# A change to a kernel

A Trainium2 kernel in raw Bass. Each change is traced through the code before it is run; then its result is given, and at the end why.

## The inputs

From the reference program:

~~~python
D_MODEL = 2048
BATCH = 1
SEQ = 512
DEPTH = 2
CHUNK = 64
Q_BLOCK = 2 * CHUNK
N_A = (DEPTH + 1) // 2
N_B = DEPTH - N_A
D_RNN = 5 * D_MODEL // 4
LRU_BLOCKS = 10
LRU_BW = D_RNN // LRU_BLOCKS
CONV_W = 4
LRU_C = 8.0
N_HEADS = 16
HEAD_DIM = 128
D_ATTN = N_HEADS * HEAD_DIM
EPS = 1e-6
kernel_name = "hawk_stickbreak_yoco_trunk"
_drawn_inputs = setup_inputs
def setup_inputs(seed: int = 0) -> dict:
    key = jax.random.key(seed)
    ks = jax.random.split(key, 20)
    def nrm(k, shape, scale):
        return jax.random.normal(k, shape, jnp.float32) * scale
    x = nrm(ks[0], (BATCH, SEQ, D_MODEL), 1.0)
    a_norm = 1.0 + nrm(ks[1], (N_A, D_MODEL), 0.01)
    a_w_in = nrm(ks[2], (N_A, D_MODEL, 2 * D_RNN), D_MODEL ** -0.5)
    a_conv_w = nrm(ks[3], (N_A, CONV_W, D_RNN), CONV_W ** -0.5)
    a_conv_b = nrm(ks[4], (N_A, D_RNN), 0.01)
    a_w_r = nrm(ks[5], (N_A, LRU_BLOCKS, LRU_BW, LRU_BW), LRU_BW ** -0.5)
    a_b_r = nrm(ks[6], (N_A, D_RNN), 0.01)
    a_w_i = nrm(ks[7], (N_A, LRU_BLOCKS, LRU_BW, LRU_BW), LRU_BW ** -0.5)
    a_b_i = nrm(ks[8], (N_A, D_RNN), 0.01)
    u = jax.random.uniform(ks[9], (N_A, D_RNN), jnp.float32, minval=0.9, maxval=0.999)
    a_root = u ** (1.0 / LRU_C)
    a_lambda = jnp.log(a_root) - jnp.log1p(-a_root)
    a_w_out = nrm(ks[10], (N_A, D_RNN, D_MODEL), D_RNN ** -0.5)
    kv_norm = 1.0 + nrm(ks[11], (D_MODEL,), 0.01)
    w_kv = nrm(ks[12], (D_MODEL, 2 * D_ATTN), D_MODEL ** -0.5)
    b_norm = 1.0 + nrm(ks[13], (N_B, D_MODEL), 0.01)
    b_w_in = nrm(ks[14], (N_B, D_MODEL, 2 * D_ATTN), D_MODEL ** -0.5)
    b_w_out = nrm(ks[15], (N_B, D_ATTN, D_MODEL), D_ATTN ** -0.5)
    final_norm = 1.0 + nrm(ks[16], (D_MODEL,), 0.01)
    return {
        "x": x, "a_norm": a_norm, "a_w_in": a_w_in, "a_conv_w": a_conv_w,
        "a_conv_b": a_conv_b, "a_w_r": a_w_r, "a_b_r": a_b_r, "a_w_i": a_w_i,
        "a_b_i": a_b_i, "a_lambda": a_lambda, "a_w_out": a_w_out,
        "kv_norm": kv_norm, "w_kv": w_kv, "b_norm": b_norm, "b_w_in": b_w_in,
        "b_w_out": b_w_out, "final_norm": final_norm,
    }
def setup_inputs(seed=0):
    import zlib
    import numpy as np
    out = dict(_drawn_inputs(seed))
    spreads = {}
    factors = {'a_norm': 8.0,
     'a_b_r': 8.0,
     'a_b_i': 8.0,
     'kv_norm': 8.0,
     'b_norm': 8.0,
     'final_norm': 5.808}
    for name, (base, spread) in spreads.items():
        noise = np.random.default_rng([zlib.crc32(name.encode()), seed]).standard_normal(out[name].shape)
        drawn = base * np.exp(spread * noise) if base else spread * noise
        out[name] = __import__('jax').numpy.asarray(drawn.astype(out[name].dtype))
    for name, factor in factors.items():
        out[name] = (out[name] * factor).astype(out[name].dtype)
    return out
~~~

## The kernel

This version passes the check below. Parts that the changes do not touch are left out, as marked.

~~~python
from contextlib import ExitStack
from itertools import count
import concourse.bass as bass
from concourse import mybir
F32 = mybir.dt.float32
F32R = mybir.dt.float32r
ACT = mybir.ActivationFunctionType
ALU = mybir.AluOpType
AX = mybir.AxisListType
P = 128
S = 512
D = 2048
# ... lines 13 to 17 left out
PAIRS = HEADS // 2
# ... lines 19 to 22 left out
RING = 4
AHEAD = 12
LOOK = AHEAD - RING
TURN = 10
N1, N2, N3 = 36, 20, 24
# ... lines 28 to 31 left out
U4 = U3 + N3 * PAIRS
# ... lines 33 to 82 left out
def build(nc, x, a_norm, a_w_in, a_conv_w, a_conv_b, a_w_r, a_b_r, a_w_i, a_b_i, a_lambda, a_w_out,
          kv_norm, w_kv, b_norm, b_w_in, b_w_out, final_norm, out):
    with ExitStack() as ctx:
# ... lines 86 to 157 left out
        with ExitStack() as mem34:
            oa_hi = sb("oa_hi", [P, 2, PAIRS, 256], F32R, mem34)
            oa_lo = sb("oa_lo", [P, 2, PAIRS, 256], F32R, mem34)
            ost = sb("ost", [P, 2, 6, 256], F32, mem34)
# ... lines 162 to 169 left out
            with ExitStack() as mem3:
# ... lines 171 to 177 left out
                kf = sb("kf", [P, 2, S], F32, mem3)
# ... lines 179 to 277 left out
        o_f = sem("o_f")
        o_hi_ready = sem("o_hi_ready")
        o_lo_ready = sem("o_lo_ready")
# ... lines 281 to 287 left out
        ost_copied = sem("ost_copied")
        s2o_raw = sem("s2o_raw")
        s2o_hi = sem("s2o_hi")
        s2o_lo = sem("s2o_lo")
        so_step = sem("so_step")
        o_out = sem("o_out")
# ... lines 294 to 318 left out
        def f(ap):
            return ap.bitcast(F32)
# ... lines 321 to 346 left out
        def out_steps(q):
            k = q + AHEAD - N3
            if k < RING - 1:
                return [k]
            if k < RING:
                return list(range(k, VRING))
            return [2 * k - RING + VRING - RING, 2 * k - RING + VRING - RING + 1]
# ... lines 354 to 369 left out
        def _(sp):
# ... lines 371 to 378 left out
            def at(col, width=256):
                return bass.ds(col if isinstance(col, int) else sp.snap(col), width)
# ... lines 381 to 468 left out
            def operand_load(q):
# ... lines 470 to 473 left out
                elif slot < RING:
# ... lines 475 to 508 left out
            def o_store(p, half):
                sp.wait_ge(o_lo_ready, p * 2 + 3)
                dst = o_scratch[at(p, 1), :, :].rearrange("n p c -> (n p) c")
                sp.dma_start(dst, ost[:, half, 0:5, :].rearrange("p a c -> p (a c)")).then_inc(o_out, 16)
            def weights3(it, half, first=False):
                p = half if first else it * 2 + half
                for j in range(N3):
                    if first and half == 0 and j < RING:
                        sp.wait_ge(op_lo, VOPS - RING + j + 1)
                    load(src3(p, j), j, False, p * N3 + (U3 + j))
# ... lines 519 to 523 left out
                    elif j == V_LOAD:
# ... lines 525 to 527 left out
                    if j == W_OUT[1] - N3 and not (first and half == 0):
# ... lines 529 to 542 left out
            def out_load(q):
# ... lines 544 to 547 left out
                elif slot < RING:
# ... lines 549 to 559 left out
            for q in range(VOPS):
# ... lines 561 to 565 left out
                if q == 10:
                    sp.wait_ge(w_used, U4)
                    sp.wait_ge(o_out, 32 + 16 * (PAIRS - 1))
# ... lines 569 to 576 left out
                if q == 24:
                    sp.wait_ge(s2o_lo, PAIRS)
# ... lines 579 to 581 left out
                    sp.wait_ge(o_out, 32 + 16 * PAIRS)
# ... lines 583 to 592 left out
        def _(pe):
# ... lines 594 to 696 left out
            def value_product(q):
                g, i, name = operand(q)
                if name == "p1":
# ... lines 700 to 703 left out
                    elif i == 0:
# ... lines 705 to 750 left out
            def proj3(it, half, j):
                u = it * (2 * N3) + (U3 + N3 * half + j)
                unit_t(j, u, bank3(half, j % N3), x_hi, x_lo, 2 * (j % 8), KD)
# ... lines 754 to 773 left out
            def values(it, half, h):
                pe.wait_ge(wt_lo_ready, it * 12 + (6 * half + 3 * h + 3))
                pe.wait_ge(v_lo_ready, it * 2 + (half + 1))
                if h == 1:
                    pe.wait_ge(o_f, it * 4 + (2 * half + 1))
# ... lines 779 to 783 left out
            def pair_rest(it, half, next_unit):
                for j in range(TURN, N3 + TURN):
# ... lines 786 to 797 left out
                    if j < N3:
                        proj3(it, half, j)
                    else:
                        next_unit(j - N3)
            for j in range(TURN):
                proj3(0, 0, j)
            with pe.Fori(0, B3 - 1) as it:
                pair_rest(it, 0, lambda j: proj3(it, 1, j))
                pair_rest(it, 1, lambda j: proj3(it, 0, 2 * N3 + j))
            O_LEFT = {"p6": (oa_hi, oa_lo, 0), "p1": (oa_hi, oa_lo, 1)}
            O_PART = {"p7": 0, "p5": 1, "p2": 2, "p4": 3, "p3": 4}
            O_BANK = {"p1": (0, 1), "p2": (0, 1), "p6": (2, 3), "p7": (4, 5), "p4": (4, 5), "p5": (6, 7), "p3": (6, 7)}
            def out_product(q):
                g, i, name = out_operand(q)
                if name == "p1":
                    if g == 0:
                        pe.wait_ge(o_lo_ready, 1 + 2 * i + 1)
                    elif i == 0:
                        pe.wait_ge(c11o_ready, 2 * g)
                if name == "p6":
                    if g == 0:
                        pe.wait_ge(s2o_lo, i + 1)
# ... lines 820 to 825 left out
                if i == 0:
# ... lines 827 to 830 left out
                    if name == "p5":
                        pe.wait_ge(o_f, 2 * PAIRS)
# ... lines 833 to 863 left out
        def _(act):
# ... lines 865 to 911 left out
            def work1(it, pos):
                b = 1 if pos >= 26 else 0
                rel = pos - 18 * b
# ... lines 915 to 922 left out
                if pos in range(18, 26) or pos in range(36, 44):
                    b = (pos - 18) // 18
                    rel = (pos - 18) % 18
                    t0 = it * 4 + 2 * b
                    if rel == 0:
                        act.wait_ge(w_used, it * N1 + (U1 + 18 * b + 18))
                        for m in range(2):
                            act.wait_ge(gate_ready, it * 4 + (2 * b + m + 1))
                            nc.scalar.activation(rbuf[:, m, :], ps[4 + m][:, :], ACT.Sigmoid,
                                                 bias=cT[:, bass.ds(t0 + (C_BR + m), 1)]).then_inc(ri_ready, 1)
                        for m in range(2):
                            nc.scalar.activation(ib[:, m, :], ps[6 + m][:, :], ACT.Sigmoid,
                                                 bias=cT[:, bass.ds(t0 + (C_BI + m), 1)]).then_inc(ri_ready, 1)
                    if rel == 1:
                        for m in range(2):
                            act.wait_ge(ri_ready, it * 8 + (4 * b + m + 1))
                            nc.scalar.activation(tbuf[:, m, :], rbuf[:, m, :], ACT.Tanh,
                                                 scale=c_pos[:, bass.ds(t0 + m, 1)])
                        for m in range(2):
                            nc.scalar.activation(abuf[:, m, :], rbuf[:, m, :], ACT.Exp,
                                                 scale=c_neg[:, bass.ds(t0 + m, 1)]).then_inc(a_ready, 1)
# ... lines 944 to 950 left out
                    if rel == 6:
                        for m in range(2):
                            act.wait_ge(y_ready, it * 4 + (2 * b + m + 1))
                            nc.scalar.copy(y_hi[:, bass.ds(t0 + m, 1), :],
                                           gate[:, m:m + 1, :]).then_inc(y_hi_ready, 1)
            def body1(it, last):
                for q in range(N1):
                    hi_at(1, N1, U1, it, last, q)
                    work1(it, q + LOOK)
# ... lines 960 to 962 left out
            def work2(it, pos):
                for b in range(2):
                    if pos == 10 * b + 11:
                        for m in range(2):
                            act.wait_ge(res_step, it * 8 + (4 * b + m + 3))
                            nc.scalar.copy(x_hi[:, bass.ds(it * 4 + (2 * b + m), 1), :],
# ... lines 969 to 977 left out
            def operand_hi(q):
# ... lines 979 to 983 left out
                elif q < VRING:
# ... lines 985 to 1010 left out
            def scale(t, h):
                one = v_f[:, t, 512 * h:512 * h + 512]
                return nc.scalar.activation(one, one, ACT.Identity, scale=rs_tok[:, t:t + 1]).then_inc(v_taken, 1)
# ... lines 1014 to 1049 left out
            def body2(it, last):
                for q in range(N2):
# ... lines 1052 to 1055 left out
                    if last and LOOK <= q < LOOK + 4:
                        value_step(q - LOOK)
                    work2(it, q + LOOK)
                    if q + LOOK == 14:
                        take_x1t(it, 0)
                    if q + LOOK == 24 and not last:
                        take_x1t(it, 1)
                    if last and q == LOOK + 4:
                        value_step(4)
                    if last and q == LOOK + 5:
# ... lines 1066 to 1097 left out
            def out_hi(it, half, h):
                act.wait_ge(o_f, it * 4 + (2 * half + h + 1))
                if h == 0:
                    nc.scalar.copy(oa_hi[:, 1, bass.ds(it * 2 + half, 1), :],
                                   kf[:, 0:1, 0:256]).then_inc(o_hi_ready, 1)
                else:
                    act.wait_ge(o_out, it * 32 + (16 * half + 16))
                    nc.scalar.copy(ost[:, half, 2:4, :].rearrange("p a c -> p (a c)"),
                                   kf[:, 1, :]).then_inc(ost_copied, 1)
            def sum_out_hi(it, half):
                act.wait_ge(s2o_raw, it * 2 + (half + 1))
                nc.scalar.copy(oa_hi[:, 0, bass.ds(it * 2 + half, 1), :], ost[:, half, 5:6, :]).then_inc(s2o_hi, 1)
            def work3(it, half, pos):
                for at, (dst, c) in ((8, (q_hi, 0)), (15, (k_hi, 2))):
                    if pos == at:
                        for m in range(2):
                            act.wait_ge(qk_f, it * 8 + (4 * half + c + m + 1))
                            nc.scalar.copy(dst[:, m, :], kf[:, m, :]).then_inc(qk_hi_ready, 1)
                if pos == 20:
                    act.wait_ge(v_in, it * 32 + (16 * half + 16))
                    nc.scalar.copy(v_hi[:, :, :], f(v_lo[:, :, :])).then_inc(v_hi_ready, 1)
                if pos in (17, 23):
                    sticks(it, half, pos // 23, (3, 2))
                if pos in (18, 24):
                    sticks(it, half, pos // 24, (0, 1))
                if pos == 24:
                    act.wait_ge(qk_lo_ready, it * 8 + (4 * half + 4))
                    for m in range(2):
                        act.wait_ge(g_taken, it * 4 + (2 * half + m + 1))
                        nc.scalar.activation(kf[:, m, :], sg[:, m, :], ACT.Sigmoid).then_inc(g_sig, 1)
                if pos in (21, 27):
                    turned_hi(it, half, pos // 27)
                if pos in (26, 30):
                    out_hi(it, half, pos // 30)
                if pos == 31:
                    sum_out_hi(it, half)
            def out_step(q):
                act.wait_ge(po_full[q % VRING], 16 * (q // VRING + 1))
                if q < RING:
                    act.wait_ge(w_used, U4 - RING + q + 1)
                elif q >= VRING:
                    act.wait_ge(po_used, q - VRING + 1)
                nc.scalar.activation(out_weights(q)[0], out_staged(q), ACT.Copy).then_inc(po_hi, 1)
                for at, parts, ready in ((OB_AT, slice(0, 2), ob_hi), (OY_AT, slice(2, 5), oy_hi)):
                    if q in at:
                        i = at[q]
                        act.wait_ge(or_in, 16 * (PAIRS - 1) if i < PAIRS - 1 else 16 * PAIRS)
                        if i >= 4:
                            act.wait_ge(s2o_lo, PAIRS)
                        nc.scalar.copy(or_hi(i)[:, parts, :], or_raw[:, i, parts, :]).then_inc(ready, 1)
                g, o = divmod(q, NO)
                if o == 2 * VP + AHEAD_V - 1:
                    act.wait_ge(po_used, OUT_OPERAND[g, VP - 1, "p6"] + 1)
                    if g == 0:
                        act.wait_ge(s2o_lo, PAIRS)
                    else:
                        act.wait_ge(u_added, 6 * g)
                        act.wait_ge(c12o_ready, 2 * g)
                        act.wait_ge(c21o_ready, 2 * g)
                    for t in range(2):
                        nc.scalar.copy(uo[:, t, :], ps[2 + t][:, :]).then_inc(p6o_taken, 1)
                if o == 4 * VP + AHEAD_V + 2:
                    squares(c22o_ready, g, 2, 2 * g + 1)
                if g and o == AHEAD_V + 2:
                    squares(c11o_ready, g - 1, 0, 2 * (g - 1))
                    squares(c21o_ready, g - 1, 2, 2 * (g - 1))
                if g and o == AHEAD_V + 5:
                    squares(c12o_ready, g - 1, 0, 2 * (g - 1) + 1)
# ... lines 1166 to 1176 left out
            def body3(it, last):
                for half in range(2):
                    end = last and half == 1
                    for q in range(N3):
                        if q + LOOK == 15:
                            work3(it, half, q + LOOK)
                        if not end or q + AHEAD < N3:
                            hi_at(3, 2 * N3, U3, it, last, N3 * half + q)
                        elif q == N3 - 1:
                            sum_out_hi(it, half)
                            for n in out_steps(q):
                                out_step(n)
                        else:
                            for n in out_steps(q):
                                out_step(n)
                        if q + LOOK != 15 and not (end and q == N3 - 1):
                            work3(it, half, q + LOOK)
# ... lines 1194 to 1196 left out
            for q in range(out_steps(N3 - 1)[-1] + 1, VOPS):
                out_step(q)
# ... lines 1199 to 1214 left out
        def _(dve):
# ... lines 1216 to 1220 left out
            def lo(phase, j, slot, u):
                dve.wait_ge(hi_ready, u + 1)
                col = gain_column(phase, j)
                if col is None:
                    nc.vector.tensor_tensor(w_lo[:, slot, :], stage[:, slot, :], f(w_hi[:, slot, :]),
                                            ALU.subtract).then_inc(lo_ready, 1)
                    return
                nc.vector.scalar_tensor_tensor(w_lo[:, slot, 0:256], stage[:, slot, 0:256], cT[:, col:col + 1],
                                               f(w_hi[:, slot, 0:256]), ALU.mult, ALU.subtract)
                nc.vector.scalar_tensor_tensor(w_lo[:, slot, 256:512], stage[:, slot, 256:512],
                                               cT[:, col + 1:col + 2], f(w_hi[:, slot, 256:512]),
                                               ALU.mult, ALU.subtract).then_inc(lo_ready, 1)
# ... lines 1233 to 1235 left out
            def rsqrt(total, mean, root, tmp, dst, nth, meanwhile=None):
                link(nc.vector.tensor_scalar(mean, total, 1.0 / D, EPS, ALU.mult, ALU.add))
# ... lines 1238 to 1243 left out
                link(nc.vector.tensor_scalar(tmp, tmp, -0.5, 1.5, ALU.mult, ALU.add))
# ... lines 1245 to 1254 left out
            def x_parts(a, b):
                for k in range(a, b):
                    dve.wait_ge(x_hi_ready, k + 1)
                    nc.vector.tensor_tensor(x_lo[:, k, :], ps[4 + k % 4][:, :], f(x_hi[:, k, :]),
                                            ALU.subtract).then_inc(x_lo_ready, 1)
# ... lines 1260 to 1267 left out
            for j in range(8):
# ... lines 1269 to 1271 left out
                if j == 3:
# ... lines 1273 to 1276 left out
                    nc.vector.scalar_tensor_tensor(absl, mx, 2.0, lm, ALU.mult, ALU.add).then_inc(lam_exp, 1)
            lo(1, 8, 8 % RING, U1 + 8)
            dve.wait_ge(x_turned, KD)
            for t in (2, 3):
                xs = xraw[:, t, D - 512:D]
                link(nc.vector.tensor_tensor_reduce(xs, xs, xs, 1.0, 0.0, ALU.mult, ALU.add, ss5[:, t, 3:4]))
            dve.wait_ge(ss_ready, 14)
            link(nc.vector.tensor_reduce(ss[:, :], ss5[:, :, 0:4], AX.X, ALU.add))
# ... lines 1285 to 1289 left out
            link(nc.vector.tensor_scalar(s, e, 2.0, None, ALU.add))
# ... lines 1291 to 1294 left out
            for term in LOG1P_TERMS:
                link(nc.vector.scalar_tensor_tensor(po, po, term, s2, ALU.add, ALU.mult))
            link(nc.vector.scalar_tensor_tensor(po, po, 1.0, s, ALU.add, ALU.mult))
            link(nc.vector.scalar_tensor_tensor(po, po, 2.0, mx, ALU.mult, ALU.add))
            nc.vector.tensor_scalar(c_pos[:, :], po, LRU_C, None, ALU.mult)
            link(nc.vector.tensor_scalar(c_neg[:, :], po, -LRU_C, None, ALU.mult))
            def work1(it, pos):
                for b in range(2):
                    rel = pos - 18 * b
# ... lines 1304 to 1309 left out
                    if rel in (9, 10):
                        for tap in (0, 1) if rel == 9 else (2, 3):
                            for m in range(2):
                                wc = cT[:, bass.ds(t0 + (C_CONV + KR * tap + m), 1)]
                                src = xbp[:, m, tap:tap + S]
                                if tap == 0:
                                    dve.wait_ge(xb_taken, t0 + (m + 1))
                                    ins = nc.vector.tensor_scalar(xc[:, m, :], src, wc,
                                                                  cT[:, bass.ds(t0 + (C_CB + m), 1)],
                                                                  ALU.mult, ALU.add)
                                else:
                                    dve.wait_ge(conv_step, it * 16 + (8 * b + 2 * tap - 1 + m))
                                    ins = nc.vector.scalar_tensor_tensor(xc[:, m, :], src, wc, xc[:, m, :],
                                                                         ALU.mult, ALU.add)
# ... lines 1324 to 1334 left out
                    if rel == 20:
                        for m in range(2):
                            dve.wait_ge(a2_ready, t0 + (m + 1))
                            nc.vector.scalar_tensor_tensor(tbuf[:, m, :], rbuf[:, m, :], 1.0, tbuf[:, m, :],
                                                           ALU.add, ALU.mult).then_inc(expm1_ready, 1)
# ... lines 1340 to 1343 left out
                    if rel == 22:
# ... lines 1345 to 1349 left out
                        for m in range(2):
                            dve.wait_ge(u_ready, t0 + (m + 1))
                            nc.vector.tensor_tensor_scan(rbuf[:, m, :], abuf[:, m, :], tbuf[:, m, :], 0.0,
                                                         ALU.mult, ALU.add).then_inc(h_ready, 1)
# ... lines 1354 to 1358 left out
            def block_sum(it, c, n):
                even = cT[:, bass.ds(it * 4 + (C_GKV + 2 * (c // 2)), 1)]
                odd = cT[:, bass.ds(it * 4 + (C_GKV + 2 * (c // 2) + 1), 1)]
                b11, b12, b22, b21 = (b_raw[c % 2][:, e, :] for e in range(4))
                if n == 0:
                    dve.wait_ge(b_in[c % 2], it * 128 + (64 * (c // 2) + 64))
                    ins = nc.vector.tensor_tensor(b12, b11, b12, ALU.subtract)
                elif n == 1:
                    ins = nc.vector.tensor_scalar(b22, b22, odd, None, ALU.mult)
                else:
                    dve.wait_ge(t_made, it * 20 + (5 * c + n))
                    out, left, gain, op, right = ((b22, b12, even, ALU.add, b22), (b11, b11, even, ALU.subtract, b22),
                                                  (b21, b21, odd, ALU.subtract, b22))[n - 2]
                    ins = nc.vector.scalar_tensor_tensor(out, left, gain, right, ALU.mult, op)
                ins.then_inc(t_made, 1)
            def body1(it, last):
                for q in range(N1):
# ... lines 1376 to 1379 left out
                    work1(it, q + LOOK)
# ... lines 1381 to 1385 left out
            def work2(it, pos):
                for b in range(2):
                    if pos == 10 * b + 10:
                        dve.wait_ge(w_used, it * N2 + (U2 + 10 * b + 10))
                        dve.wait_ge(acc_step, it * 4 + (2 * b + 2))
                        for part in range(2):
                            for m in range(2):
                                tile = bass.ds(it * 4 + (2 * b + m), 1)
                                if part == 0:
                                    sums = ps[4 * b + m][:, :].rearrange("p (a n) -> p a n", a=1)
                                    ins = nc.vector.tensor_tensor(x1[:, m:m + 1, :], sums,
                                                                  f(x_hi[:, tile, :]), ALU.add)
                                else:
                                    dve.wait_ge(res_step, it * 8 + (4 * b + m + 1))
                                    ins = nc.vector.tensor_tensor(x1[:, m:m + 1, :], x1[:, m:m + 1, :],
                                                                  f(x_lo[:, tile, :]), ALU.add)
                                ins.then_inc(res_step, 1)
                    if pos == 10 * b + 12:
                        for m in range(2):
                            tile = bass.ds(it * 4 + (2 * b + m), 1)
                            dve.wait_ge(x1_hi_ready, it * 4 + (2 * b + m + 1))
                            nc.vector.tensor_tensor(x_lo[:, tile, :], x1[:, m:m + 1, :], f(x_hi[:, tile, :]),
                                                    ALU.subtract).then_inc(x1_lo_ready, 1)
            def operand_lo(q):
# ... lines 1410 to 1412 left out
                if name in ("p1", "p2", "p3", "p5"):
                    odd = name in ("p2", "p3")
                    ins = nc.vector.scalar_tensor_tensor(lo_w, v_staged(q), kv_gain(2 * i + odd), f(hi_w),
                                                         ALU.mult, ALU.subtract)
                else:
                    ins = nc.vector.tensor_tensor(lo_w, v_staged(q), f(hi_w), ALU.subtract)
                ins.then_inc(op_lo, 1)
            def sum_lo(which, i):
                dve.wait_ge(s_hi_ready[which], i + 1)
                nc.vector.tensor_tensor(s_lo[:, which, i, :], s_raw[:, which, i, :], f(s_high(which, i)),
                                        ALU.subtract).then_inc(s_lo_ready[which], 1)
            def make_u2(g):
                for t in range(2):
                    dve.wait_ge(p6_taken, 2 * g + t + 1)
                    nc.vector.tensor_tensor(u2[:, t, :], u2[:, t, :], ps[2 + t][:, :],
                                            ALU.add).then_inc(u2_ready, 1)
            def make_u3(g):
# ... lines 1430 to 1432 left out
                for t in range(2):
                    dve.wait_ge(u2_ready, 2 * g + t + 1)
                    nc.vector.tensor_tensor(v_f[:, 2 + t, 512:1024], u2[:, t, :], ps[4 + t][:, :],
                                            ALU.add).then_inc(u3_ready, 1)
            def make_c22(g):
                dve.wait_ge(op_used, OPERAND[g, VP - 1, "p5"] + 1)
                for t in range(2):
                    dve.wait_ge(u3_ready, 2 * g + t + 1)
                    nc.vector.tensor_tensor(v_f[:, 2 + t, 512:1024], v_f[:, 2 + t, 512:1024], ps[6 + t][:, :],
                                            ALU.subtract).then_inc(c22_ready, 1)
            def make_c21(g):
                dve.wait_ge(op_used, OPERAND[g, VP - 1, "p4"] + 1)
                for t in range(2):
                    nc.vector.tensor_tensor(v_f[:, 2 + t, 0:512], u2[:, t, :], ps[4 + t][:, :],
                                            ALU.add).then_inc(c21_ready, 1)
            def make_c12(g):
                dve.wait_ge(op_used, OPERAND[g, VP - 1, "p3"] + 1)
                for t in range(2):
                    nc.vector.tensor_tensor(v_f[:, t, 512:1024], u2[:, t, :], ps[6 + t][:, :],
                                            ALU.subtract).then_inc(c12_ready, 1)
# ... lines 1453 to 1476 left out
            def body2(it, last):
                for q in range(N2):
# ... lines 1479 to 1482 left out
                    if last and LOOK <= q < LOOK + 4:
                        value_step(q - LOOK)
                    if not last or q + LOOK != 22:
                        work2(it, q + LOOK)
                    if last and q == LOOK + 4:
                        value_step(4)
                    if last and q == LOOK + 5:
# ... lines 1490 to 1505 left out
            def sticks(it, half, h, tiles):
                for i in tiles:
                    n, idx = P * (i + 1), I_ORDER.index(i)
                    a, w = K_OFF[i], W_OFF[i]
                    dve.wait_ge(sig_ready, it * 32 + (16 * half + 8 * h + 2 * idx + 2))
                    back = keep[:, a + n - 1::-1] if a == 0 else keep[:, a + n - 1:a - 1:-1]
                    nc.vector.tensor_tensor_scan(back, back, masked[:, S - 1:S - 1 - n if n < S else None:-1], 1.0,
                                                 ALU.mult, ALU.max).then_inc(stick_ready, 1)
                for i in tiles:
                    n, idx = P * (i + 1), I_ORDER.index(i)
                    a, w = K_OFF[i], W_OFF[i]
                    dve.wait_ge(stick_ready, it * 16 + (8 * half + 4 * h + idx + 1))
                    dve.wait_ge(wgt_masked, it * 16 + (8 * half + 4 * h + idx + 1))
                    nc.vector.tensor_tensor(wgt[:, w:w + n], wgt[:, w:w + n], keep[:, a + 1:a + 1 + n],
                                            ALU.mult).then_inc(wgt_ready, 1)
            def turned_lo(it, half, h):
                for n, (bank, a, w) in enumerate(BANK_COLS):
                    dve.wait_ge(wt_hi_ready, it * 12 + (6 * half + 3 * h + n + 1))
                    nc.vector.tensor_tensor(wt_lo[:, a:a + w], ps[bank][:, 0:w], f(wt_hi[:, a:a + w]),
                                            ALU.subtract).then_inc(wt_lo_ready, 1)
            def out_f(it, half, h):
# ... lines 1527 to 1532 stand in the diff
                    nc.vector.tensor_tensor(sg[:, m, :], ps[bank3(half, 16) + m][:, :], rb[:, :],
                                            ALU.mult).then_inc(g_taken, 1)
            def work3(it, half, pos):
                for at, c in ((8, 0), (15, 2)):
                    if pos == at:
                        bank = bank3(half, 4 * c)
                        dve.wait_ge(w_used, it * (2 * N3) + (U3 + N3 * half + 4 * c + 8))
                        if c == 0:
                            dve.wait_ge(o_lo_ready, it * 4 + (2 * half + 1))
                        else:
                            dve.wait_ge(qk_lo_ready, it * 8 + (4 * half + 2))
                        for m in range(2):
                            nc.vector.tensor_tensor(kf[:, m, :], ps[bank + m][:, :], rb[:, :],
                                                    ALU.mult).then_inc(qk_f, 1)
                if pos == 20:
                    dve.wait_ge(v_hi_ready, it * 2 + (half + 1))
                    nc.vector.tensor_tensor(v_lo[:, :, :], f(v_lo[:, :, :]), f(v_hi[:, :, :]),
                                            ALU.subtract).then_inc(v_lo_ready, 1)
                if pos in (18, 24):
                    sticks(it, half, pos // 24, (3, 2))
                if pos in (19, 25):
                    sticks(it, half, pos // 25, (0, 1))
                if pos == 25:
                    for m in range(2):
                        dve.wait_ge(g_sig, it * 4 + (2 * half + m + 1))
                        nc.vector.tensor_tensor(sg[:, m, :], sg[:, m, :], kf[:, m, :],
                                                ALU.mult).then_inc(sg_ready, 1)
                if pos in (21, 27):
# ... lines 1561 to 1566 stand in the diff
                b11, b12, b22, b21 = (wb[g][:, e, :] for e in range(4))
                out, left, right, op = ((b12, b11, b12, ALU.subtract), (b22, b22, b12, ALU.add),
                                        (b11, b11, b22, ALU.subtract), (b21, b21, b22, ALU.subtract))[n]
                if n == 0:
                    dve.wait_ge(wb_in[g], it * 128 + (64 * half + 64))
                else:
                    dve.wait_ge(wb_made[g], it * 8 + (4 * half + n))
                nc.vector.tensor_tensor(out, left, right, op).then_inc(wb_made[g], 1)
            def out_step(q):
                hi_w, lo_w = out_weights(q)
                dve.wait_ge(po_hi, q + 1)
                nc.vector.tensor_tensor(lo_w, out_staged(q), f(hi_w), ALU.subtract).then_inc(po_lo, 1)
                for at, parts, high, ready in ((OB_AT, slice(0, 2), ob_hi, ob_lo), (OY_AT, slice(2, 5), oy_hi, oy_lo)):
                    if q in at:
                        i = at[q]
                        dve.wait_ge(high, i + 1)
                        nc.vector.tensor_tensor(or_lo[:, i, parts, :], or_raw[:, i, parts, :],
                                                f(or_hi(i)[:, parts, :]), ALU.subtract).then_inc(ready, 1)
                g, o = divmod(q, NO)
                if o == 2 * VP + AHEAD_V:
                    for t in range(2):
                        dve.wait_ge(p6o_taken, 2 * g + t + 1)
                        nc.vector.tensor_tensor(uo[:, t, :], uo[:, t, :], ps[t][:, :], ALU.add).then_inc(uo_ready, 1)
                for e, (t, h) in enumerate(((2, 1), (3, 1), (2, 0), (3, 0), (0, 1), (1, 1))):
                    if o == 2 * VP + AHEAD_V + 3 + e:
                        if g == 0 and e == 0:
                            dve.wait_ge(x1t_in, 16 * TT)
                        dve.wait_ge(uo_ready, 2 * g + t % 2 + 1)
                        piece(lambda x: nc.vector.tensor_tensor(x, x, uo[:, t % 2, :], ALU.add), g, t, h, u_added)
                if o == 4 * VP + AHEAD_V - 1:
                    dve.wait_ge(po_used, OUT_OPERAND[g, VP - 1, "p7"] + 1)
                    for t in (2, 3):
                        dve.wait_ge(u_added, 6 * g + t - 1)
                        piece(lambda x: nc.vector.tensor_tensor(x, x, ps[2 + t][:, :], ALU.add), g, t, 1, p7o_added)
                if o == 4 * VP + AHEAD_V:
                    dve.wait_ge(po_used, OUT_OPERAND[g, VP - 1, "p5"] + 1)
                    for t in (2, 3):
                        dve.wait_ge(p7o_added, 2 * g + t - 1)
                        piece(lambda x: nc.vector.tensor_tensor(x, x, ps[4 + t][:, :], ALU.subtract), g, t, 1,
                              c22o_ready)
                if g and o == AHEAD_V - 2:
                    make_c11(g - 1)
                if g and o == AHEAD_V - 1:
                    make_c21(g - 1)
                if g and o == AHEAD_V:
                    make_c12(g - 1, 0)
                    make_c12(g - 1, 1)
                if g and o in GAIN_AT:
                    t, c = GAIN_AT[o]
                    if o == min(GAIN_AT):
                        dve.wait_ge(g_fin_in, 16)
                        dve.wait_ge(x2_sq, 8)
                    x = x2[:, t, 512 * c:512 * c + 512]
                    nc.vector.tensor_tensor(x, x, g_fin[:, 512 * c:512 * c + 512], ALU.mult)
# ... lines 1621 to 1624 left out
            def make_c11(g):
                dve.wait_ge(po_used, OUT_OPERAND[g, VP - 1, "p2"] + 1)
                for t in range(2):
                    piece(lambda x: nc.vector.tensor_tensor(x, x, ps[t][:, :], ALU.add), g, t, 0, c11o_ready)
            def make_c21(g):
                dve.wait_ge(po_used, OUT_OPERAND[g, VP - 1, "p4"] + 1)
                for t in (2, 3):
                    dve.wait_ge(u_added, 6 * g + t + 1)
                    piece(lambda x: nc.vector.tensor_tensor(x, x, ps[2 + t][:, :], ALU.add), g, t, 0, c21o_ready)
            def make_c12(g, t):
                if g < VG - 1:
                    dve.wait_ge(po_used, OUT_OPERAND[g, VP - 1, "p3"] + 1)
                else:
                    dve.wait_ge(last_done, t + 1)
                dve.wait_ge(u_added, 6 * g + t + 5)
                piece(lambda x: nc.vector.tensor_tensor(x, x, ps[6 + t][:, :], ALU.subtract), g, t, 1, c12o_ready)
            def body3(it, last):
                for half in range(2):
                    end = last and half == 1
                    for q in range(N3):
                        if q + LOOK == 15:
                            work3(it, half, q + LOOK)
                        if q + LOOK == 24:
# ... lines 1648 to 1659 stand in the diff
            body3(B3 - 1, True)
            for q in range(out_steps(N3 - 1)[-1] + 1, VOPS):
                out_step(q)
            g = VG - 1
            make_c11(g)
            make_c21(g)
            def gain(t, c):
                x = x2[:, t, 512 * c:512 * c + 512]
                nc.vector.tensor_tensor(x, x, g_fin[:, 512 * c:512 * c + 512], ALU.mult).then_inc(gained, 1)
            dve.wait_ge(x2_sq, 14)
            for t, c in ((2, 3), (3, 3), (2, 2), (3, 2)):
                gain(t, c)
            def finish(n, t, squared):
                one = slice(t, t + 1)
                dve.wait_ge(x2_sq, squared)
                link(nc.vector.tensor_reduce(ss[:, one], ss5[:, t, 0:4], AX.X, ALU.add))
                rsqrt(ss[:, one], small[:, 0, one], small[:, 1, one], small[:, 2, one], rs_tok[:, one], 3 + n)
            for n, t in enumerate((2, 3)):
                finish(n, t, 14)
                if n == 0:
                    dve.wait_ge(gained, 4)
                nc.vector.tensor_scalar(x2[:, t, D // 2:D], x2[:, t, D // 2:D], rs_tok[:, t:t + 1], None,
# ... lines 1682 to 1694 left out
        def _(pool):
# ... lines 1696 to 1703 left out
            with pool.Fori(0, BLOCKS) as n:
                for m in range(2):
                    pool.wait_ge(xc_hi_ready, n * 2 + (m + 1))
                    nc.gpsimd.tensor_tensor(xc_lo[:, m, :], xc[:, m, :], f(xc_hi[:, m, :]),
                                            ALU.subtract).then_inc(xc_lo_ready, 1)
# ... lines 1709 to 1711 left out
                for m in range(2):
                    pool.wait_ge(y_hi_ready, n * 2 + (m + 1))
                    nc.gpsimd.tensor_tensor(y_lo[:, bass.ds(n * 2 + m, 1), :], gate[:, m:m + 1, :],
                                            f(y_hi[:, bass.ds(n * 2 + m, 1), :]),
                                            ALU.subtract).then_inc(y_lo_ready, 1)
            for half in range(2):
                nc.gpsimd.memset(acc[:, 256 * half:256 * half + 256], 0.0).then_inc(acc_step, 1)
            def token_sums(n):
                one = n if isinstance(n, int) else bass.ds(n, 1)
# ... lines 1721 to 1725 left out
                one_sum = lambda which: s_raw[:, which, one, :]
                for nth, (which, lhs, rhs, op) in enumerate(((S1, half(x_even, 1), half(x_odd, 1), ALU.add),
                                                             (S3, half(x_even, 1), half(x_even, 0), ALU.subtract),
                                                             (S2, one_sum(S1), half(x_even, 0), ALU.subtract),
                                                             (S4, one_sum(S2), half(x_odd, 0), ALU.subtract))):
# ... lines 1731 to 1735 left out
            def squares(n):
                for m in range(2):
# ... lines 1738 to 1740 left out
                    nc.gpsimd.tensor_tensor(acc[:, :], acc[:, :], sq[:, m, :], ALU.add).then_inc(acc_step, 1)
# ... lines 1742 to 1749 left out
            pool.wait_ge(c12_ready, 2 * VG)
            def below_diagonal(block, fill):
                return nc.gpsimd.affine_select(out=block, in_=block, compare_op=ALU.is_gt, fill=fill, base=0,
                                               pattern=[[-1, P]], channel_multiplier=1)
            nc.gpsimd.memset(ost[:, 0, 5, :], 0.0).then_inc(o_out, 32)
            nc.gpsimd.memset(keep[:, :], 1.0).then_inc(o_lo_ready, 1)
            nc.gpsimd.memset(masked[:, :], 0.0).then_inc(mask_made, 1)
            nc.gpsimd.memset(seen[:, :], 1.0).then_inc(mask_made, 1)
            pool.wait_ge(mask_made, 2)
            below_diagonal(masked[:, S - P:S], 1.0)
            below_diagonal(seen[:, :], 0.0).then_inc(mask_made, 1)
            pool.wait_ge(mask_made, 3)
            def attention_parts(it, half):
                p = it * 2 + half
                for dst, src, c in ((q_lo, q_hi, 0), (k_lo, k_hi, 2)):
                    for m in range(2):
                        pool.wait_ge(qk_hi_ready, p * 4 + (c + m + 1))
                        nc.gpsimd.tensor_tensor(dst[:, m, :], kf[:, m, :], f(src[:, m, :]),
                                                ALU.subtract).then_inc(qk_lo_ready, 1)
                for h in range(2):
                    for idx, i in enumerate(I_ORDER):
# ... lines 1771 to 1795 stand in the diff
_INS = ["x", "a_norm", "a_w_in", "a_conv_w", "a_conv_b", "a_w_r", "a_b_r", "a_w_i", "a_b_i", "a_lambda",
        "a_w_out", "kv_norm", "w_kv", "b_norm", "b_w_in", "b_w_out", "final_norm"]
def kernel(**inputs):
    import numpy as _np
    import concourse.bacc as _bacc
    from concourse import mybir as _mybir
    from concourse.bass_utils import run_bass_kernel_spmd as _run
    nc = _bacc.Bacc("TRN2", target_bir_lowering=False, num_devices=1, dynamic_dma_scratch_size=1024)
    f32 = _mybir.dt.float32
    arrays, args = {}, []
    for name in _INS:
        a = _np.ascontiguousarray(inputs[name])
        arrays[f"in_{name}"] = a
        args.append(nc.dram_tensor(f"in_{name}", a.shape, _mybir.dt.from_np(a.dtype), kind="ExternalInput").ap())
    args.append(nc.dram_tensor("out_0", (1, S, D), f32, kind="ExternalOutput").ap())
    build(nc, *args)
    r = _run(nc, [arrays], core_ids=[0])
    return r.results[0]["out_0"]
~~~

## The check

Each version is built for the chip and then run in the instruction-level simulator with its race detector on. The run must end, and the outputs must be finite and agree with the reference within bounds. A version can fail by a data race, a semaphore race, a deadlock, NaN or inf, wrong values, a read of memory that it has not written, or a refusal by the build. The simulator fills memory that was never written with NaN and refuses most reads of bytes that still belong to an earlier tile. The race detector takes semaphore waits and drains, with what follows from them, as order. Queue order serves between TensorE's matmuls and transposes, except in the row-tile case below; on another engine it does not order a compute instruction's write after an earlier compute instruction's read, whatever the distance. It also counts as data races, when nothing orders them, two engines on one PSUM bank and 32-partition quadrant, reads included; two matmuls from different row tiles of one tiling mode into one bank and quadrant; and two Pool instructions in which different Q7 cores both read or both write the same 16 partitions, the cores being counted from each operand's start partition. A wait on an engine's compute instruction covers its earlier compute instructions. Most reads of SBUF or PSUM bytes last written under another tensor's name are refused, padding included.

## Change 1, to the kernel above

~~~diff
--- before.py
+++ after.py
@@ -1527,6 +1527,30 @@
                 dve.wait_ge(pv_done, it * 4 + (2 * half + h + 1))
                 dve.wait_ge(sg_ready, it * 4 + (2 * half + h + 1))
                 nc.vector.tensor_tensor(kf[:, h, :], ps[7][:, :], sg[:, h, :], ALU.mult).then_inc(o_f, 1)
+            def out_sums(it, half, pos):
+                p = it * 2 + half
+                one = bass.ds(p, 1)
+                a11, a21, a12, a22 = (kf[:, h:h + 1, c:c + 256] for h in range(2) for c in (0, 256))
+                s3_o, s1_o, s4_o, s2_o = (ost[:, half, n:n + 1, :] for n in (0, 1, 4, 5))
+                if pos == 28:
+                    dve.wait_ge(o_hi_ready, p + 1)
+                    nc.vector.tensor_tensor(oa_lo[:, 1, one, :], a11, f(oa_hi[:, 1, one, :]),
+                                            ALU.subtract).then_inc(o_lo_ready, 1)
+                if pos == 30:
+                    dve.wait_ge(o_f, p * 2 + 2)
+                    dve.wait_ge(o_out, p * 16 + 16)
+                    nc.vector.tensor_tensor(s1_o, a21, a22, ALU.add).then_inc(so_step, 1)
+                    dve.wait_ge(so_step, p * 2 + 1)
+                    nc.vector.tensor_tensor(s2_o, s1_o, a11, ALU.subtract).then_inc(s2o_raw, 1)
+                    nc.vector.tensor_tensor(s3_o, a21, a11, ALU.subtract).then_inc(so_step, 1)
+                if pos == 31:
+                    dve.wait_ge(s2o_raw, p + 1)
+                    dve.wait_ge(so_step, p * 2 + 2)
+                    dve.wait_ge(ost_copied, p + 1)
+                    nc.vector.tensor_tensor(s4_o, s2_o, a12, ALU.subtract).then_inc(o_lo_ready, 1)
+                    dve.wait_ge(s2o_hi, p + 1)
+                    nc.vector.tensor_tensor(oa_lo[:, 0, one, :], s2_o, f(oa_hi[:, 0, one, :]),
+                                            ALU.subtract).then_inc(s2o_lo, 1)
             def take_gate(it, half):
                 dve.wait_ge(w_used, it * (2 * N3) + (U3 + N3 * half + 24))
                 for m in range(2):
@@ -1561,6 +1585,8 @@
                     turned_lo(it, half, pos // 27)
                 if pos in (26, 30):
                     out_f(it, half, pos // 30)
+                if pos in (28, 30, 31):
+                    out_sums(it, half, pos)
             def weight_sum(it, half, n):
                 g, n = divmod(n, 4)
                 p = it * 2 + half
@@ -1648,12 +1674,16 @@
                             take_gate(it, half)
                         if not end or q + AHEAD < N3:
                             lo_at(3, 2 * N3, U3, it, last, N3 * half + q)
+                        elif q == N3 - 1:
+                            work3(it, half, q + LOOK)
+                            for n in out_steps(q):
+                                out_step(n)
                         else:
                             for n in out_steps(q):
                                 out_step(n)
                         if q in W_SUM:
                             weight_sum(it, half, W_SUM[q])
-                        if q + LOOK != 15:
+                        if q + LOOK != 15 and not (end and q == N3 - 1):
                             work3(it, half, q + LOOK)
             with dve.Fori(0, B3 - 1) as it:
                 body3(it, False)
@@ -1771,25 +1801,6 @@
                         pool.wait_ge(sig_ready, p * 16 + (8 * h + 2 * idx + 2))
                         diagonal = wgt[:, W_OFF[i] + P * i:W_OFF[i] + P * i + P]
                         nc.gpsimd.tensor_tensor(diagonal, diagonal, seen[:, :], ALU.mult).then_inc(wgt_masked, 1)
-                one = bass.ds(p, 1)
-                a11, a21, a12, a22 = (kf[:, h:h + 1, c:c + 256] for h in range(2) for c in (0, 256))
-                s3_o, s1_o, s4_o, s2_o = (ost[:, half, n:n + 1, :] for n in (0, 1, 4, 5))
-                pool.wait_ge(o_hi_ready, p + 1)
-                nc.gpsimd.tensor_tensor(oa_lo[:, 1, one, :], a11, f(oa_hi[:, 1, one, :]),
-                                        ALU.subtract).then_inc(o_lo_ready, 1)
-                pool.wait_ge(o_f, p * 2 + 2)
-                pool.wait_ge(o_out, p * 16 + 16)
-                nc.gpsimd.tensor_tensor(s1_o, a21, a22, ALU.add).then_inc(so_step, 1)
-                pool.wait_ge(so_step, p * 2 + 1)
-                nc.gpsimd.tensor_tensor(s2_o, s1_o, a11, ALU.subtract).then_inc(s2o_raw, 1)
-                pool.wait_ge(s2o_raw, p + 1)
-                nc.gpsimd.tensor_tensor(s3_o, a21, a11, ALU.subtract).then_inc(so_step, 1)
-                pool.wait_ge(so_step, p * 2 + 2)
-                pool.wait_ge(ost_copied, p + 1)
-                nc.gpsimd.tensor_tensor(s4_o, s2_o, a12, ALU.subtract).then_inc(o_lo_ready, 1)
-                pool.wait_ge(s2o_hi, p + 1)
-                nc.gpsimd.tensor_tensor(oa_lo[:, 0, one, :], s2_o, f(oa_hi[:, 0, one, :]),
-                                        ALU.subtract).then_inc(s2o_lo, 1)
             with pool.Fori(0, B3) as it:
                 for half in range(2):
                     attention_parts(it, half)
~~~

### Trace

1. Hunks in the diff's order.
- DVE gains `out_sums` at pos 28, 30, 31. It reads `kf`, `oa_hi`, `ost`, writes `oa_lo` and `ost` rows 0, 1, 4, 5, and increments `o_lo_ready`, `so_step`, `s2o_raw`, `s2o_lo`.
- DVE `work3` calls it after `out_f`.
- DVE `body3`, only in the last pair at q = 23, runs `work3` before `out_step`; the later call is skipped there.
- Pool `attention_parts` loses the same seven tensor operations with their waits on `o_hi_ready`, `o_f`, `o_out`, `so_step`, `s2o_raw`, `ost_copied`, `s2o_hi`.

2. Legality. All new operands are SBUF, start at partition 0 and are 256 wide, as `[P, 1, 256]`. Vector tensor_tensor takes two SBUF inputs, and both start in one quadrant, so the hang form on the Trainium skill's Vector page does not apply. F32R outputs and a runtime index on DVE already occur in `work2`'s `x_lo[:, tile, :]`. No buffer is added.

3. Does each DVE read see finished data? At pos 28, `o_hi_ready >= p + 1` comes from ACT's `out_hi(h=0)`, which waited on `o_f` for the a11 write. At pos 30, `o_f >= 2p + 2` covers both halves of `kf`. s2 reads s1 after `so_step >= 2p + 1`. s4 reads s2 after `s2o_raw >= p + 1`. The last subtraction reads `oa_hi[:, 0]` after `s2o_hi >= p + 1`. The Vector page warns that queue order does not make a read after write safe; every such pair here has a wait. s3 follows s2 with no wait, but reads only `kf` and writes another row.

4. Counts. `o_lo_ready` starts with Pool's 1; DVE adds 2 per pair. p = 0 gives 2, 3; p = 3 gives 8, 9; p = 7 gives 16, 17. PE's `1 + 2 * i + 1` and SP's `p * 2 + 3` match these. Could Pool's first increment race with DVE's? DVE has waited for `o_lo_ready >= 1` at pos 8 of pair 0, so it precedes them. `so_step` gives 2p + 1 and 2p + 2, now all from DVE.

5. Overwrites of `kf`. At pos 8 of pair p + 1, DVE waits for `o_lo_ready >= 2p + 3`, met by s4 of pair p. That wait covers its earlier DVE reads, and s4 itself waited on `ost_copied`, so ACT's read of `kf[:, 1]` is over. The pos 28 read and ACT's `o_hi_ready` copy are covered too.

6. Overwrites of `ost`. `half` alternates. `o_out >= 16p + 16` is 16 and 32 for p = 0, 1, both met by the memset's 32, and 48 for p = 2, the store of pair 0. Row 5 is not in the store (`0:5`). Is DVE's read of row 5 by the final subtraction of pair p - 2 ordered before s2 of pair p? DVE waits in pair p - 1 on `so_step` of a later DVE instruction, which covers it. ACT's read was covered by `s2o_hi`. Closed.

7. Removed Pool waits. Pool now reaches pair p + 1 sooner and may overwrite `q_lo` while PE reads pair p's. Its remaining wait is `qk_hi_ready`. ACT increments that after `qk_f`; DVE increments `qk_f` after `o_lo_ready >= 2p + 3`, behind `out_f(h=1)`, which waited `pv_done` for pair p. The value matmuls follow the score matmuls whose weights they use. So the chain orders Pool after them. `wgt` still waits `sig_ready`.
Consumers that used `s2o_lo` to cover Pool also remain covered: DVE waited on `wgt_masked` for all four tiles of both heads before `s2o_lo`.

8. Steady-state cycle test, pos = q + 8. pos 28 (q = 20) needs ACT's pos 26 (q = 18). At q = 22, DVE issues `out_f(h=1)` before `out_sums`; ACT's pos 30 needs only that `o_f` and `o_out`. ACT's pos 31 needs `s2o_raw` from DVE's pos 30. DVE's pos 31 then needs `ost_copied` (ACT q = 22) and `s2o_hi` (ACT q = 23), with s4 issued before the second wait. ACT at q = 23 needs no DVE work later than `s2o_raw`. Its `hi_at` is also needed by DVE's own `lo` at q = 23. No cycle.

9. Does SP introduce one? s4 is now behind DVE's `lo_at` at q = 23, which needs the load of unit j = 11 of the next pair. Previously s4 could follow ACT's q = 22. If `o_store` stood before that load, SP would wait on `o_lo_ready` while DVE waits on SP. The call site of `o_store` is in left-out lines, and `W_OUT` is not printed, so this stays open and is not a finding.

10. Last pair, q = 12 to 23, k = q - 12. For k = 7 (q = 19) the steps are VRING + 6 and VRING + 7, so ACT waits for `po_used` 7 and 8. For k = 8 they need 9 and 10. For k = 10 they need 13 and 14; for k = 11, 15 and 16.
Which unit is pair 7's p1? DVE gives its `o_lo_ready = 16` only at q = 20, after that trip's `out_step`. If all p1 came first, unit 7 would be that product, and q = 19 would lock: DVE waits `po_hi`, ACT waits PE, PE waits DVE's later pos 28.

11. The order is in left-out lines, but the printed drains bear on it. `p7` is drained at `4 * VP + AHEAD_V - 1` and `p5` one step later, although each has VP units. `p2`, `p4`, `p3` are drained at `AHEAD_V - 2`, `- 1` and `AHEAD_V`. Such adjacent drains fit products interleaved by i, ending on consecutive units. Also p1 has no drain wait other than p6's, so p1 precedes p6. An interleaved p1, p6 order, with VP equal to the eight pairs, puts pair 7's p1 at unit 14. Then q = 19 to 22 need units 0 to 13, from pairs 0 to 6, already made.

12. At q = 23, `po_used` 15 and 16 need units 14 and 15, and ACT's out step at `2 * VP + AHEAD_V - 1` waits for `po_used` of the last p6, hence `s2o_lo >= 8`. ACT runs `sum_out_hi` before its out steps, and DVE's new branch runs `work3` before its own. So `s2o_hi`, then `s2o_lo`, come before either engine needs `po_hi` of those steps. Without the branch DVE would lock; with it this closes. The `not (end and q == N3 - 1)` guard keeps pos 31 from running twice.
SP's `q == 24` wait on `s2o_lo` was already behind ACT's q = 22 steps; DVE consumes those same steps before its pos 31, so no new load is demanded first.

13. Forecast: a pass. The riskiest new access is DVE's pos 31 chain in the last pair, closed by `elif q == N3 - 1: work3(it, half, q + LOOK)` against ACT's early `sum_out_hi`. What remains is a possible deadlock through the unprinted `o_store` position or product order; no printed line shows a race or wrong value.

Verdict before the run: it passes the check (chance of passing: 77 in 100).

### Result

The version passed the check. It also gave the right result on a Trainium2 chip.

## Why change 1 passed

A near version deadlocked:

~~~text
DeadlockException: Deadlock detected!
simulate(): machine quiescent with 8 timeline(s) still parked — deadlock:
  Core 0: PE waits for DVE, DVE waits for ACT, ACT waits for PE.
  The program has branches, so an instruction said to be still to come may never run.
  Core 0: PE is stuck at I-6688 (EventSemaphore, just before kernel.py:596): s2o_lo (Sem221) is 7 and must be >= 8. DVE I-12578 (TensorTensor, kernel.py:1552) would add 1, but comes 5 instructions after I-12568, where DVE is stuck.
[cut]
~~~

From that version to this one:

~~~diff
--- before.py
+++ after.py
@@ -1675,4 +1675,8 @@
                         if not end or q + AHEAD < N3:
                             lo_at(3, 2 * N3, U3, it, last, N3 * half + q)
+                        elif q == N3 - 1:
+                            work3(it, half, q + LOOK)
+                            for n in out_steps(q):
+                                out_step(n)
                         else:
                             for n in out_steps(q):
@@ -1680,5 +1684,5 @@
                         if q in W_SUM:
                             weight_sum(it, half, W_SUM[q])
-                        if q + LOOK != 15:
+                        if q + LOOK != 15 and not (end and q == N3 - 1):
                             work3(it, half, q + LOOK)
             with dve.Fori(0, B3 - 1) as it:
~~~

The tightest place is the last pair's trip q = 23. There ACT runs `sum_out_hi` and then its out steps, which first wait for staged loads and, for q >= VRING, for `po_used`. DVE's `out_step` waits `po_hi` from those ACT steps. PE's p6 product waits `s2o_lo` at `i + 1`, which for the last pair is 8.

With the old order DVE ran `out_step` before `work3`, so the `s2o_lo` increment at pos 31 stood behind `po_hi`. The near version's message shows that: PE is stuck with `s2o_lo` at 7 needing 8, the increment comes at DVE I-12578, 5 instructions after I-12568 where DVE is stuck, and DVE waits for ACT while ACT waits for PE. The exact waits on which ACT and DVE stand are cut; by the code they are likely `po_used` and `po_hi`.

The branch `elif q == N3 - 1:` puts `work3(it, half, q + LOOK)` first, so `oa_lo[:, 0, one, :]` is written and `s2o_lo` reaches 8 before DVE waits `po_hi` of that trip's out steps. ACT's matching branch already gives `s2o_hi` ahead of its out steps. The guard `not (end and q == N3 - 1)` keeps pos 31 from running twice. The rule, a cycle of in-order queues and semaphores, comes from the code and the message.

The trace in hindsight. Step 12 decided it: it named the DVE branch, said that DVE would lock without it, and the near version's message bears that out. Step 9 left the place of `o_store` open and steps 10 and 11 inferred the product order from the drains, with the order itself in left-out lines; the pass shows that neither deadlocks in the simulator, though the order itself stays unprinted, and the chip run gave the right result. Recounted: k = 11 at q = 23 gives `po_used` 15 and 16, `o_lo_ready` gives 16 and 17 for p = 7, and `o_out` needs 48 at p = 2, all as traced. One count is false: step 1 says that Pool loses seven tensor operations, but the diff removes six, the same six that DVE gains; nothing later rests on it.

To carry over. When work moves onto an engine whose later steps wait on consumers of that work, check the last iteration's in-order queue: the increment must be issued before any wait that depends on it through other engines.
